# A change to a kernel

A Trainium2 kernel in raw Bass. Each change is traced through the code before it is run; then its result is given, and at the end why.

## The inputs

From the reference program:

~~~python
D_MODEL = 1024
BATCH = 1
SEQ = 256
DEPTH = 2
HEAD_DIM = 64
CONV_CH = 512
CONV_K = 3
FOX_HEADS = 8
FOX_WIDTH = FOX_HEADS * HEAD_DIM
EVEN_IN = 3 * CONV_CH + 3 * FOX_WIDTH + FOX_HEADS
Q_BLOCK = 128
NSA_GROUPS = 4
NSA_HPG = 4
NSA_HEADS = NSA_GROUPS * NSA_HPG
NSA_WIDTH = NSA_HEADS * HEAD_DIM
NSA_KV = NSA_GROUPS * HEAD_DIM
CMP_LEN = 32
CMP_STRIDE = 16
SLC_LEN = 64
SLC_TOPN = 16
WINDOW = 512
SLC_QCHUNK = 16
ODD_IN = NSA_WIDTH + 6 * NSA_KV + 3 * NSA_HEADS
REL_BUCKETS = 32
REL_MAX_DIST = 128
PEER_HEADS = 8
PEER_NKEYS = 128
PEER_EXPERTS = PEER_NKEYS * PEER_NKEYS
PEER_QDIM = 128
PEER_TOPK = 16
PEER_CHUNK = 128
N_EVEN = (DEPTH + 1) // 2
N_ODD = DEPTH // 2
EPS = 1e-6
NEG_INF = -1e30
FORCE_SCORE = 1e6
N_HEADS = D_MODEL // HEAD_DIM
SWA_Q_HEADS = N_HEADS // 2
SWA_KV_HEADS = max(1, SWA_Q_HEADS // 4)
MOBA_HEADS = N_HEADS - SWA_Q_HEADS
SWA_WIDTH = SWA_Q_HEADS * HEAD_DIM
SWA_KV_WIDTH = SWA_KV_HEADS * HEAD_DIM
MOBA_WIDTH = MOBA_HEADS * HEAD_DIM
def setup_inputs(seed=0):
    out = dict(first_inputs(seed))
    for name, value in second_inputs(seed + 1).items():
        if name != "x":
            out[name + "_2"] = value
    return out
def setup_inputs(seed=0):
    import zlib
    import numpy as np
    out = dict(_drawn_inputs(seed))
    spreads = {}
    factors = {'ada_b': 3.166,
     'even_q_g': 8.0,
     'even_k_g': 8.0,
     'odd_b_gate': 48.79,
     'odd_q_g': 8.0,
     'odd_k_g': 8.0,
     'odd_cmp_pos': 4.393,
     'ada_b_2': 2.764,
     'mix_b_in_2': 5.7,
     'attn_sinks_2': 4.736,
     'group_gain_2': 8.207,
     'rel_table': 4.234}
    for name, (base, spread) in spreads.items():
        noise = np.random.default_rng([zlib.crc32(name.encode()), seed]).standard_normal(out[name].shape)
        drawn = base * np.exp(spread * noise) if base else spread * noise
        out[name] = jnp.asarray(drawn.astype(out[name].dtype))
    for name, factor in factors.items():
        out[name] = (out[name] * factor).astype(out[name].dtype)
    return out
~~~

## The kernel

This version passes the check below. Parts that the changes do not touch are left out, as marked.

~~~python
import math
from contextlib import ExitStack
import numpy as np
import concourse.bass as bass
from concourse import mybir
F32 = mybir.dt.float32
F32R = mybir.dt.float32r
U32 = mybir.dt.uint32
ALU = mybir.AluOpType
ACT = mybir.ActivationFunctionType
AX = mybir.AxisListType
P = 128
S = 256
TT = S // P
D = 1024
KD = D // P
# ... lines 17 to 24 left out
FF = 2816
NF = FF // P
NE = 128
# ... lines 28 to 46 left out
NVEC = 30
# ... lines 48 to 71 left out
FFN_UNITS = 3 * NF
HYB_UNITS = 2 + 16 + 8
HYB_SPLIT = 12 + 8
PHASES = ["mix0", "peer0", "mix1", "peer1", "ffn0", "hyb0", "ffn1", "ffn2", "hyb1", "ffn3"]
_SIZE = {"mix0": MIX0_UNITS, "mix1": MIX1_UNITS, "peer": PEER_UNITS, "ffn": FFN_UNITS, "hyb": HYB_UNITS}
def phase_units(name):
    return _SIZE[name] if name in _SIZE else _SIZE[name[:-1]]
def program(nc, xT, par, tab, vrow, cond, ada, stream, out):
# ... lines 80 to 82 left out
    for ph in phases:
# ... lines 84 to 90 left out
    for ph in PHASES:
        split0[ph] = nsplit
        nsplit += {"p": 2 * NE - NPLAIN, "f": 3 * NF, "h": HYB_SPLIT, "m": 0}[ph[0]]
    xhi0, xlo0 = {}, {}
    xhis = xlos = 0
    for ph in PHASES:
# ... lines 97 to 99 left out
    norm_no = {"mix0": 0, "peer0": 1, "mix1": 2, "peer1": 3}
    k = 4
    for ph in PHASES[4:]:
        norm_no[ph] = k
        k += 2
    with ExitStack() as ctx:
        place = {}
        def sb(name, shape, dt=F32):
            place[name] = -(-nc.sbuf_base // 32) * 32
            return ctx.enter_context(nc.sbuf_tensor(name, shape, dt))
        def over(name, other, shape, at=0, dt=F32R):
            return nc.alloc_sbuf_tensor_at(name, shape, dt, offset=place[other] + 4 * at)
        def sem(name):
# ... lines 113 to 118 stand in the diff
        hT = sb("hT", [P, KD, S])
        ring = sb("ring", [P, SLOTS, UNIT])
        mods = sb("mods", [P, NVEC, KD])
        prm = sb("prm", [P, NPAR])
# ... lines 123 to 129 stand in the diff
        pick = sb("pick", [P, 7, NE])
        flat = arena[:].rearrange("p a b -> p (a b)")
# ... lines 132 to 137 left out
        def pc(name, i=0, n=None):
            a, w = COL[name]
            return prm[:, a + i:a + i + (w - i if n is None else n)]
        ident, ones, bd, iota = pc("ident"), pc("ones"), pc("bd"), pc("iota")
        eps = small[:, 0:1]
        sq = cut(KD * S).rearrange("p (a b) -> p a b", a=KD)
# ... lines 144 to 160 left out
        assert og_at % 8 == 0 and late_at % 8 == 0 and late_at >= og_at + 2 * KD * S and late_at >= sum_at + 2 * NF * S
# ... lines 162 to 175 left out
        rows = cut(4).rearrange("p (a b) -> p a b", a=2)
# ... lines 177 to 200 left out
        ada_start = cut(FIRST * D).rearrange("p (a n) -> p a n", a=FIRST)
        assert used[0] <= ffn_at
        adaw = score[:].rearrange("p a g n -> p (a g n)").rearrange("p (a n) -> p a n", a=SLOTS)
        cond_late = hT[:].rearrange("p a b -> p (a b)")[:, 0:D]
        used[0] = end_at
        cond_ffn = cut(D)
        ada_ffn = cut(SLOTS * D).rearrange("p (a n) -> p a n", a=SLOTS)
        used[0] = sum_at
        hparts = over("hidden_parts", "arena", [P, 2, NF, S], sum_at)
        cut(2 * NF * S)
# ... lines 211 to 213 left out
        r_si = sb("r_si", [P, 16, TOPK], U32)
        r_sif = pick[:, 2:4, :].rearrange("p a b -> p (a b)").rearrange("p (g k) -> p g k", g=16)
        r_cv = pick[:, 4, :].rearrange("p (g k) -> p g k", g=PH)
        r_ci = sb("r_ci", [P, PH, TOPK], U32)
        r_ab = sb("r_ab", [P, 2, NE], U32)
        r_abf = pick[:, 5:7, :]
        r_out = sb("r_out", [P, TT, 3, NE])
        r_outT = sb("r_outT", [P, 3, S])
# ... lines 222 to 243 left out
        ysb = flat[:, NE * S - TT * D:].rearrange("p (t n) -> p t n", t=TT)
        pq = stat
        xt = x[:].rearrange("p a b -> p (a b)").rearrange("p (t d) -> p t d", t=TT)
# ... lines 247 to 253 stand in the diff
        o_root, o_inv = tok[:, 20:24], tok[:, 24:28]
        passed = sem("passed")
# ... lines 256 to 321 left out
        og_sum = sem("og_sum")
        og_std = sem("og_std")
# ... lines 324 to 331 stand in the diff
        y_rooted = sem("y_rooted")
        x_squared = sem("x_squared")
        x_halved = sem("x_halved")
# ... lines 335 to 375 left out
            return PHASES.index(ph) >= 4
        def row_no(ph):
            return PHASES.index(ph) - 3
        def row_of(ph):
            return arow[:, 1 if ph.startswith("hyb") else 0, :]
        def piece_of(a, k):
            return a[:, k // 2, k % 2 * 512:(k % 2 + 1) * 512]
        def hx(kt):
            return ps[4 + kt // 2][:, kt % 2 * S:(kt % 2 + 1) * S]
        def next_hyb(ph):
            i = PHASES.index(ph) + 1
            return PHASES[i] if i < len(PHASES) and PHASES[i].startswith("hyb") else None
# ... lines 388 to 409 left out
        def wait_unit(pe, unit, it=0, per=0):
# ... lines 411 to 416 left out
        def parts_of(unit, n):
            if n in (split0["ffn0"] - 2, split0["ffn0"] - 1):
                return late[:, n % 2, :], low_of(unit)
            if n in (split0["ffn1"] + 2, split0["ffn2"] + 2, split0["ffn3"] + 2):
                return spare[:], low_of(unit)
            extra = late if n >= split0["ffn0"] else early
            four = n >= split0["ffn0"] or any(0 <= n - split0[ph] < DIRECT - NPLAIN for ph in ("peer0", "peer1"))
            return (extra if four and n % 4 >= 2 else whi)[:, n % 2, :], low_of(unit)
        def wait_used(eng, unit, it=0, per=0):
# ... lines 426 to 431 left out
        def _(sp):
            sp.dma_start(cond_early, cond[0:1, 0:D].to_broadcast([P, D])).then_inc(c_in, 16)
# ... lines 434 to 469 left out
        def _(pe):
# ... lines 471 to 490 left out
            def products_first(banks, unit, n, x_from, h_from):
# ... lines 492 to 505 left out
                for e, (out, (hi, lo)) in enumerate(zip(banks, parts)):
# ... lines 507 to 511 left out
            def products_t(bank, unit, n=P, it=0, per=0, brow=None):
                w = slot_of(unit)
                wait_unit(pe, unit, it, per)
                for tt in range(TT):
# ... lines 516 to 519 left out
                    if brow is not None:
                        mm = pe.matmul(out, ones[0:1, :], brow, start=False, stop=True)
                mm.then_inc(unit_done, 1)
            def busy(k, bank=ps[3]):
                for _ in range(k):
                    pe.matmul(bank[:, 0:P], ones, ones, start=True, stop=True)
            def sum_two(no, q):
                pe.wait_ge(sq_ready, 4 * no + q + 1)
                for kt in (2 * q, 2 * q + 1):
                    mm = pe.matmul(ps[0][:, 0:S], ones, sq[:, kt, :], start=(kt == 0), stop=(kt == KD - 1))
                if q == 3:
                    mm.then_inc(ss_ready, 1)
# ... lines 532 to 543 stand in the diff
                    for kt in range(KD):
                        mm = pe.matmul(hx(kt)[:, tt * P:(tt + 1) * P], xt[:, tt, kt * P:(kt + 1) * P], stat[:, tt, 0:P],
                                       start=True, stop=True)
# ... lines 547 to 550 left out
            def finish(unit, n, banks, lhs):
                parts = [parts_of(unit + e, n + e) for e in range(2)]
                for tt in range(TT):
                    toks = slice(tt * P, (tt + 1) * P)
                    for b in range(2):
                        cols = slice(b * 512, (b + 1) * 512)
                        for e, (hi, lo) in enumerate(parts):
# ... lines 558 to 567 left out
            def scores(g, k, inst):
# ... lines 569 to 575 left out
                else:
                    row = inst.get("row")
                    for tt in range(TT):
                        out = bank[:, 0:P] if tt == 0 else bank[:, P:TW]
                        n = P * (tt + 1)
                        mm = pe.matmul(out, inst["q"][h, tt * P:(tt + 1) * P], inst["k"][h, 0:n],
                                       start=True, stop=row is None)
                        if row is not None:
                            mm = pe.matmul(out, ones[0:1, :], row(n), start=False, stop=True)
# ... lines 585 to 618 left out
            def spread(unit, n, f):
                hi, lo = parts_of(unit, n)
                pe.wait_ge(wlo_ready, n + 1)
                for tt in range(TT):
                    toks = slice(tt * P, (tt + 1) * P)
                    for c, (part, w) in enumerate(((0, hi), (0, lo), (1, hi))):
                        for b in range(2):
                            mm = pe.matmul(ps[4 + 2 * tt + b][:, :], hparts[:, part, f, toks], w[:, b * 512:(b + 1) * 512],
                                           start=f == 0 and c == 0, stop=False)
                mm.then_inc(unit_done, 1)
# ... lines 629 to 643 left out
            def mix0(u):
# ... lines 645 to 675 left out
                insts = [dict(half=f, kind="full", q=qs_all[:, r], k=ks[:, r], begins=True, ends=True, last=f == 1,
                              v=[v_sb[:, 2 * r + b, f * HD:f * HD + HD] for b in range(2)],
                              row=lambda n, hd=2 * r + f: cumrow[0:1, hd, 0:n]) for r in range(4) for f in range(2)]
# ... lines 679 to 861 left out
            def hyb(ph, l, u):
# ... lines 863 to 917 left out
                for grp in range(2):
                    for tt in range(TT):
                        for kt in range(4):
                            mm = pe.matmul(ps[3][:, 2 * grp + tt:2 * grp + tt + 1], sq[:, 4 * grp + kt, tt * P:(tt + 1) * P],
                                           ones[:, 0:1], start=(kt == 0), stop=(kt == 3))
# ... lines 923 to 930 left out
            def ffn(ph, no, u):
                n = split0[ph]
                def column(c, it):
                    pe.wait_ge(ffn_h, it * 4 + (NF * no + c + 1))
# ... lines 935 to 937 left out
                pe.wait_ge(ffn_h, NF * no + 2)
                products_first([ps[w][:, 0:S] for w in range(3)], u, n, xlo0[ph], KD * norm_no_h[ph])
                products_split(ps[3][:, 0:S], u + 3, n + 3, xparts[:, 0], xparts[:, 1])
                with pe.Fori(0, NF // 4) as i:
# ... lines 942 to 959 stand in the diff
                keys = pc("keys", l * NE, NE)
                def query(hd):
# ... lines 962 to 1013 left out
                for k in range(DIRECT, DIRECT + BEFORE):
                    if k == DIRECT + 2:
                        for tt in range(TT):
                            pe.wait_ge(route_ready, TT * l + tt + 1)
                            for w, out in enumerate((ps[4][:, 0:S], route_j, route_g)):
                                mm = pe.transpose(out[:, tt * P:(tt + 1) * P], r_out[:, tt, w, :], ident)
# ... lines 1020 to 1034 left out
                ends = 8 if l else 4
                with pe.Fori(0, (NE - ends) // 4 - 1) as i:
                    for k in range(4, 8):
# ... lines 1038 to 1048 stand in the diff
                                                      x[:, kt, tt * P:(tt + 1) * P], ident)
                            mm.then_inc(x_turned, 1)
# ... lines 1051 to 1060 left out
                for b in range(2):
                    pe.wait_ge(y_act, b + 1)
                    pe.wait_ge(y_dve, b + 1)
                    for k in range(4 * b, 4 * b + 4):
                        for tt in range(TT):
                            c0 = (k % 2) * S + tt * P
                            mm = pe.transpose(ps[k // 2][:, c0:c0 + P], ysb[:, tt, k * P:(k + 1) * P], ident)
# ... lines 1068 to 1070 left out
            for ph in phases:
                if late_phase(ph):
                    turn_x(PHASES.index(ph) - 4, ps[0] if phases[phases.index(ph) - 1].startswith("hyb") else ps[3])
                elif ph != "peer1":
                    sum_squares(norm_no[ph])
                if ph != "mix0" and not late_phase(ph):
                    busy(13, ps[4])
                if ph == "mix0":
                    pe.wait_ge(tab_ready, 1)
                    for a, name in enumerate(("rel", "rel2")):
# ... lines 1081 to 1088 left out
                elif ph == "mix1":
                    mix1(u)
                elif ph.startswith("peer"):
                    peer(ph, int(ph[-1]), u)
                elif ph.startswith("ffn"):
                    ffn(ph, int(ph[-1]), u)
                else:
                    hyb(ph, int(ph[-1]), u)
        @block.scalar
        def _(act):
            def high(unit, n, it=0, per=0):
                hi, _ = parts_of(unit, n)
                wait_unit(act, unit, it, per)
                nc.scalar.copy(hi, raw_of(unit)).then_inc(whi_ready, 1)
            def have(func):
                act.drain()
                nc.scalar.activation(small[:, 30:31], eps, func)
            def norm_in(no, ph):
                i = phases.index(ph)
                have(ACT.Sqrt)
                for q in range(4):
                    if i:
                        act.wait_ge(x_ready, KD * (i - 1) + 2 * q + 2)
                    nc.scalar.activation(sq[:, 2 * q:2 * q + 2, :], x[:, 2 * q:2 * q + 2, :], ACT.Square).then_inc(sq_ready, 1)
                act.wait_ge(ss_ready, no + 1)
                nc.scalar.activation(stat[:, 0], ps[0][:, 0:S], ACT.Sqrt, bias=eps, scale=1.0 / D).then_inc(std_ready, 1)
                if ph.startswith("peer"):
                    have(ACT.Gelu_apprx_tanh)
            def shift(ph, vec):
                n = norm_no_h[ph]
                for kt in range(KD):
                    act.wait_ge(mid_ready, KD * n + kt + 1)
                    nc.scalar.activation(hT[:, kt, :], hT[:, kt, :], ACT.Identity, bias=mods[:, vec, kt:kt + 1]).then_inc(h_ready, 1)
            def turned_in(ph):
                no = PHASES.index(ph) - 4
                for kt in range(KD):
                    act.wait_ge(hx_ready, 4 * no + kt // 2 + 1)
                    out = xparts[:, 0, kt, :] if ph.startswith("ffn") else hT[:, kt, :]
                    nc.scalar.activation(out, hx(kt), ACT.Identity, bias=mods[:, vec_of(ph), kt:kt + 1],
# ... lines 1128 to 1138 stand in the diff
            def x_rooted_of(ph, tt):
                no = PHASES.index(ph) - 3
                act.drain()
                act.wait_ge(x_halved, TT * no + tt + 1)
                nc.scalar.activation(x_root[:, tt:tt + 1], x_sum[:, 2 * tt + 1:2 * tt + 2], ACT.Sqrt,
                                     bias=x_half[:, tt:tt + 1], scale=1.0 / D).then_inc(x_rooted, 1)
            def norm_out(ph, unit_last):
                no = PHASES.index(ph) - 4
                more = ph != phases[-1]
                def y_square(k):
                    if ph.startswith("hyb"):
                        act.wait_ge(y_mixed, 4 * int(ph[-1]) + k + 1)
                        y = piece_of(yt, k)
                    else:
                        if k < 3:
                            act.wait_ge(y_bank, 3 * row_no(ph) + k + 1)
# ... lines 1155 to 1158 left out
                def y_rooted_of(tt):
                    act.drain()
                    act.wait_ge(y_halved, TT * no + tt + 1)
                    nc.scalar.activation(y_root[:, tt:tt + 1], y_sum[:, 2 * tt + 1:2 * tt + 2], ACT.Sqrt,
                                         bias=y_half[:, tt:tt + 1], scale=1.0 / D).then_inc(y_rooted, 1)
# ... lines 1164 to 1182 left out
            def head_norm(c, bank, n=S, b=0, sums=ps[3]):
                nc.scalar.activation(hsq[:, 0:n], bank[:, 0:n], ACT.Square).then_inc(hn_sq, 1)
                act.wait_ge(hn_ss, c + 1)
                nc.scalar.activation(hstd[:, b, 0:n], sums[:, 0:n], ACT.Sqrt, bias=eps, scale=1.0 / HD).then_inc(hn_std, 1)
# ... lines 1187 to 1213 left out
            def mix0(u):
# ... lines 1215 to 1235 left out
                def conv(r):
# ... lines 1237 to 1239 left out
                    nc.scalar.copy(ccs, ps[(3 * r) % 2][:, 0:S]).then_inc(conv_c, 1)
# ... lines 1241 to 1251 left out
            def mix1(u):
# ... lines 1253 to 1282 left out
                def filled(j):
                    if j < 4:
                        wait_used(act, u + j)
                        nc.scalar.copy(kcv[:, j, :], ps[2 + j % 2][:, 0:S]).then_inc(kv_raw, 1)
# ... lines 1287 to 1303 left out
                    elif j == 16:
                        act.wait_ge(cmp_mm, 2)
                        nc.scalar.copy(vc_sb[0:NCMP, :, :], ps[3][0:NCMP, 0:2 * P].rearrange("p (a b) -> p a b", a=2)).then_inc(cmp_vc, 1)
                    elif j in (23, 27):
# ... lines 1308 to 1311 left out
                        nc.scalar.activation(sq[:, 2 * p:2 * p + 2, :], raw, ACT.Square).then_inc(hn_sq, 1)
# ... lines 1313 to 1327 left out
            def hyb(ph, l, u):
                n = split0[ph]
                act.drain()
                for q in range(4):
                    nc.scalar.copy(xparts[:, 0, 2 * q:2 * q + 2, :], hT[:, 2 * q:2 * q + 2, :]).then_inc(xhi_ready, 1)
# ... lines 1333 to 1335 left out
                nc.scalar.copy(v_sb[:, 2:4, :], ps[2][:, 0:S].rearrange("p (a b) -> p a b", a=2)).then_inc(v_ready, 1)
                wait_used(act, u + 2)
                nc.scalar.copy(v_sb[:, 0:2, :], ps[0][:, 0:S].rearrange("p (a b) -> p a b", a=2)).then_inc(v_ready, 1)
# ... lines 1339 to 1343 left out
                def gained(r):
# ... lines 1345 to 1347 left out
                    nc.scalar.activation(sq[:, chunk, :], oT[:, chunk, :], ACT.Square).then_inc(osq_ready, 1)
                for i in range(4):
# ... lines 1350 to 1362 left out
                    if i < 3:
                        wait_used(act, b + 3)
                        e = 4 * ((i + 1) % 2)
                        nc.scalar.copy(v_sb[:, e:e + 2, :], ps[0][:, 0:S].rearrange("p (a b) -> p a b", a=2)).then_inc(v_ready, 1)
# ... lines 1367 to 1376 left out
                have(ACT.Sqrt)
# ... lines 1378 to 1382 left out
                nc.scalar.activation(o_root, ps[3][:, 0:4], ACT.Sqrt, bias=eps, scale=1.0 / 512).then_inc(og_std, 1)
# ... lines 1384 to 1390 left out
            def ffn(ph, no, u):
# ... lines 1392 to 1395 left out
                def column(c, it=0, per=0, seen=0):
# ... lines 1397 to 1404 left out
                    act.wait_ge(ffn_h, seen + (NF * no + c + 3))
                    nc.scalar.copy(hparts[:, 0, seen + c, :], hid[:, c % 2, :]).then_inc(hhi_ready, 1)
                with act.Fori(0, NF // 4) as i:
                    for c in range(4):
                        column(c, i, 8, i * 4)
                for c in range(NF - 2, NF):
                    column(c)
                u, n = u + 2 * NF, n + 2 * NF
                with act.Fori(0, 2) as i:
                    for e in range(8):
                        wait_used(act, u + e, i, 8)
                        high(u + e + 3, n + e + 3, i, 8)
# ... lines 1417 to 1427 stand in the diff
                    if hd >= 2:
                        act.wait_ge(ps_ready, PH * l + hd - 1)
                    nc.scalar.copy(pq[:, hd % 2, :], ps[hd % 2][:, 0:S]).then_inc(pq_ready, 1)
                    act.wait_ge(ps_ready, PH * l + hd + 1)
                    for half in range(2):
                        c = nc.scalar.copy(score[:, :, 2 * hd + half, :],
# ... lines 1434 to 1438 left out
                for q in range(4):
                    nc.scalar.copy(xhi[:, 2 * q:2 * q + 2, :], hT[:, 2 * q:2 * q + 2, :]).then_inc(xhi_ready, 1)
# ... lines 1441 to 1458 left out
                for j in range(DIRECT):
                    gelu(j)
                    if j in EXP_AFTER:
# ... lines 1462 to 1464 left out
                        have(ACT.Gelu_apprx_tanh)
# ... lines 1466 to 1476 left out
                def activations_high(j, slot):
                    nc.scalar.copy(ahi[:, slot, :], arena[:, j, :]).then_inc(ahi_ready, 1)
# ... lines 1479 to 1502 left out
                        high(u + e + 2, n + e + 2, i, 4)
                for k in range(NE - ends, NE - 2):
# ... lines 1505 to 1512 stand in the diff
                            have(ACT.Sqrt)
                        e = k - NE + 6
                        c = nc.scalar.copy(piece_of(xt, e), ps[e][:, :])
# ... lines 1516 to 1531 left out
                for b in range(2):
                    nc.scalar.copy(ysb[:, 0, b * 512:(b + 1) * 512], ps[4 + b][:]).then_inc(y_act, 1)
# ... lines 1534 to 1537 left out
            for ph in phases:
                if late_phase(ph):
                    turned_in(ph)
                else:
                    norm_in(norm_no[ph], ph)
                    if ph == "mix0":
                        act.wait_ge(ada_read, 2)
                    shift(ph, vec_of(ph))
# ... lines 1546 to 1548 left out
                elif ph == "mix1":
                    mix1(u)
                elif ph.startswith("peer"):
                    peer(ph, int(ph[-1]), u)
                elif ph.startswith("ffn"):
                    ffn(ph, int(ph[-1]), u)
                else:
                    hyb(ph, int(ph[-1]), u)
# ... lines 1557 to 1560 left out
        def _(dve):
# ... lines 1562 to 1566 left out
            def norm_low(ph, xl, xh, freed=None):
                for q in range(4):
                    if freed is not None and q < 3:
                        dve.wait_ge(h_free, freed + q + 1)
                    elif freed is not None:
# ... lines 1572 to 1575 left out
            def norm_in(ph, vec, gain):
                V.scalar_tensor_tensor(out=acol[:], in0=mods[:, vec + 1, :], scalar=1.0, in1=gain, op0=ALU.add, op1=ALU.mult)
                if ph != "mix0":
                    dve.wait_ge(std_ready, norm_no[ph] + 1)
                    V.reciprocal(stat[:, 1], stat[:, 0])
                dve.drain()
                for kt in range(KD):
                    V.scalar_tensor_tensor(out=hT[:, kt, :], in0=x[:, kt, :], scalar=acol[:, kt:kt + 1], in1=stat[:, 1],
                                           op0=ALU.mult, op1=ALU.mult).then_inc(mid_ready, 1)
            def gain_of(ph):
# ... lines 1586 to 1600 stand in the diff
            def x_halved_of(ph, tt):
                no = PHASES.index(ph) - 3
                halved(x_half[:, tt:tt + 1], x_sum[:, 2 * tt:2 * tt + 1], x_squared, 4 * no + 2 * tt + 1, x_halved)
            def x_scaled_of(ph, tt):
# ... lines 1605 to 1608 left out
                V.tensor_scalar(stat[:, tt, 0:P], ident, x_inv[:, tt:tt + 1], None, ALU.mult).then_inc(x_scaled, 1)
            def turned_in(ph):
                vec = vec_of(ph)
                for q in range(4):
                    dve.wait_ge(h_ready, KD * norm_no_h[ph] + 2 * q + 2)
                    for kt in (2 * q, 2 * q + 1):
                        V.tensor_scalar(hT[:, kt, :], hx(kt), acol[:, kt:kt + 1], mods[:, vec, kt:kt + 1], ALU.mult, ALU.add)
# ... lines 1616 to 1618 left out
            def y_arrived(ph, k):
                if k < 3:
                    dve.wait_ge(y_bank, 3 * row_no(ph) + k + 1)
                else:
                    wait_used(dve, start[ph] + phase_units(ph) - 1)
            def add_gated(ph):
                nxt = next_ffn(ph)
# ... lines 1626 to 1632 stand in the diff
                    V.tensor_tensor(out=piece_of(yt, k), in0=ps[Y_BANK[k // 2][k % 2]][:, :],
                                    in1=row[:, k % 2 * 512:(k % 2 + 1) * 512], op=ALU.mult)
                    dve.drain()
# ... lines 1636 to 1647 left out
            def add_normed(ph):
                no = PHASES.index(ph) - 4
                hybrid = ph.startswith("hyb")
                more = ph != phases[-1]
                row = row_of(ph)
                nxt = next_ffn(ph)
# ... lines 1654 to 1660 stand in the diff
                    y_arrived(ph, k)
                    V.scalar_tensor_tensor(out=piece_of(yt, k), in0=ps[HYB_OUT[1][k // 2][k % 2]][:, :],
                                           scalar=o_inv[:, 2 + k // 2:3 + k // 2], in1=piece_of(yt, k),
                                           op0=ALU.mult, op1=ALU.add).then_inc(y_mixed, 1)
                def gate(k):
                    if hybrid:
# ... lines 1667 to 1670 left out
                    V.tensor_tensor(out=piece_of(gated, k), in0=y, in1=row[:, k % 2 * 512:(k % 2 + 1) * 512], op=ALU.mult)
# ... lines 1672 to 1677 left out
                def add(k):
                    V.scalar_tensor_tensor(out=piece_of(xt, k), in0=piece_of(gated, k), scalar=y_inv[:, k // 2:k // 2 + 1],
                                           in1=piece_of(xt, k), op0=ALU.mult, op1=ALU.add).then_inc(x_ready, 2)
                if hybrid:
# ... lines 1682 to 1723 left out
            def add_plain(ph, vec):
# ... lines 1725 to 1729 left out
                for n in range(KD):
                    if turned:
                        dve.wait_ge(y_turned, 4 * int(ph[-1]) + n // 2 + 1)
                    V.scalar_tensor_tensor(out=x[:, n, :], in0=y_of(n, 0 if turned else 4), scalar=mods[:, vec + 2, n:n + 1], in1=x[:, n, :],
                                           op0=ALU.mult, op1=ALU.add).then_inc(x_ready, 1)
                dve.drain()
            def head_norm(c, out, bank, gcol, n=S, b=0):
# ... lines 1737 to 1740 left out
                V.scalar_tensor_tensor(out=out, in0=bank[:, 0:n], scalar=gcol, in1=hrec[:, 0:n],
                                       op0=ALU.mult, op1=ALU.mult).then_inc(hn_out, 1)
# ... lines 1743 to 1792 left out
            def ada_take(v, c):
                dve.drain()
                V.tensor_tensor(out=mods[:, v, :], in0=vsum[:, c, :],
                                in1=pc("adab").rearrange("p (v k) -> p v k", v=NVEC)[:, v, :], op=ALU.add).then_inc(ada_read, 1)
# ... lines 1797 to 1801 left out
            def mix0(u):
# ... lines 1803 to 1811 left out
                V.scalar_tensor_tensor(out=ftmp[0:8, 1, :], in0=ftmp[0:8, 0, :], scalar=-1.0, in1=ftmp[0:8, 0, :],
                                       op0=ALU.mult, op1=ALU.min).then_inc(logf_ready, 1)
# ... lines 1814 to 1834 left out
                V.tensor_tensor_scan(cum[0:8, :], ftmp[0:8, 2, :], ftmp[0:8, 1, :], 0.0, ALU.mult, ALU.add).then_inc(cum_ready, 1)
# ... lines 1836 to 1838 left out
                def conv_mid(r):
                    dve.wait_ge(conv_c, r + 1)
                    wait_used(dve, u + 3 * r + 1)
                    V.tensor_tensor(out=u_pad[:, 2:S + 2], in0=ps[(3 * r + 1) % 2][:, 0:S], in1=ccs, op=ALU.mult).then_inc(conv_u, 1)
# ... lines 1843 to 1851 left out
                def conv_end(r):
                    dve.drain()
                    wait_used(dve, u + 3 * r + 2)
                    V.tensor_tensor(out=oT[:, r, :], in0=ps[(3 * r + 2) % 2][:, 0:S], in1=conv_t[:, 0, :],
                                    op=ALU.mult).then_inc(conv_out, 1)
# ... lines 1857 to 1873 left out
            def mix1(u, vec):
# ... lines 1875 to 1887 left out
                V.tensor_tensor(out=gsum, in0=ps[7][:, 0:TT * 48].rearrange("p (a b) -> p a b", a=TT),
                                in1=pc("bgate").unsqueeze(1).to_broadcast([P, TT, 48]), op=ALU.add).then_inc(gate_z, 1)
# ... lines 1890 to 1930 left out
                V.tensor_scalar(g3[:, 0, :, 0], g3[:, 0, :, 0], pc("rowmask"), None, ALU.mult).then_inc(gate_ready, 1)
# ... lines 1932 to 1953 left out
            def hyb(ph, l, u):
                bcol = prm[:, COL["mixb"][0] + 13 * l:COL["mixb"][0] + 13 * l + 13]
                def project(out, bank, col, scale):
                    V.tensor_scalar(out, bank[:, 0:S], col, scale, ALU.add, ALU.mult).then_inc(q_ready, 1)
# ... lines 1958 to 1974 left out
                def gained_low(r):
                    chunk = r // 2 + 4 * (r % 2)
                    dve.wait_ge(og_ready, KD * l + r + 1)
                    V.scalar_tensor_tensor(out=og[:, 1, chunk, :], in0=oT[:, chunk, :], scalar=prm[:, g0 + chunk:g0 + chunk + 1],
                                           in1=og[:, 0, chunk, :], op0=ALU.mult, op1=ALU.subtract).then_inc(og_low, 1)
# ... lines 1980 to 2020 left out
            def ffn(ph, no, u):
                n = split0[ph]
                m = ADA_FFN + 32 * no
                for f in range(NF):
# ... lines 2025 to 2032 left out
                    dve.wait_ge(silu_ready, NF * no + f + 1)
# ... lines 2034 to 2036 left out
                    V.tensor_tensor(out=hid[:, e, :], in0=ps[2 * e + 1][:, 0:S], in1=sl[:, e, :],
                                    op=ALU.mult).then_inc(ffn_h, 1)
                    low(g + 4, k + 4)
                    dve.wait_ge(hhi_ready, NF * no + f + 1)
                    V.tensor_tensor(out=hparts[:, 1, f, :], in0=hid[:, e, :], in1=hparts[:, 0, f, :],
                                    op=ALU.subtract).then_inc(hlo_ready, 1)
                u, n = u + 2 * NF, n + 2 * NF
                for f in range(NF - 2):
                    if f < NF - 3:
                        low(u + f + 3, n + f + 3)
# ... lines 2047 to 2056 stand in the diff
                u += PH
                n = split0[ph] - NPLAIN
                steps, lows = [0], [NPLAIN + POOL_LOWS]
# ... lines 2060 to 2073 left out
                def gates(tt):
# ... lines 2075 to 2080 left out
                    V.tensor_tensor(out=e3, in0=e3, in1=r_rec.unsqueeze(2).to_broadcast([P, PH, TOPK]),
                                    op=ALU.mult).then_inc(route_ready, 1)
# ... lines 2083 to 2171 left out
                def unit_times(j, it=0, per=0):
                    dve.wait_ge(gelu_ready, it * per + (NE * l + j + 3))
                    V.tensor_tensor(out=arena[:, it * per + j, :], in0=gel_of(j), in1=arena[:, it * per + j, :],
                                    op=ALU.mult).then_inc(unit_mult, 1)
                def weigh(g, it=0, per=0):
                    dve.wait_ge(g_ready, it * per + (S // 4 * l + g + 3))
                    a = arena[:].rearrange("p j (c b t) -> p j c b t", b=GB, t=4)[:, :, it + g // GB, g % GB, :]
                    V.tensor_tensor(out=a, in0=ps[4 + g % 2][:].rearrange("p (t j) -> p j t", t=4), in1=a,
                                    op=ALU.mult).then_inc(g_read, 1)
                def columns_hot(g, it=0, per=0):
                    dve.wait_ge(hot_ready, it * per + (S // 4 * l + g + 1))
                    V.tensor_tensor(out=hot_j[:, g % 2], in0=iota.unsqueeze(1).to_broadcast([P, 4, NE]),
                                    in1=route_j.rearrange("p (c b t) -> p c b t", b=GB, t=4)[:, it + g // GB, g % GB, :]
                                    .unsqueeze(2).to_broadcast([P, 4, NE]), op=ALU.is_equal).then_inc(column_ready, 1)
# ... lines 2186 to 2232 left out
                for e in range(NE):
# ... lines 2234 to 2236 left out
                    if e >= 8 and e % 5 in (0, 2):
                        if m == EARLY + 48 * l:
                            dve.wait_ge(c_ready, 2 + l)
# ... lines 2240 to 2246 stand in the diff
                    return
                wait_used(dve, u + NE - 1)
# ... lines 2249 to 2267 left out
            V.tensor_scalar(tabs[0:32, h0:h0 + 512], tabs[0:32, h0:h0 + 512], -1.0, None, ALU.mult).then_inc(tab_ready, 1)
# ... lines 2269 to 2275 left out
            for ph in phases:
                vec = vec_of(ph)
                if not late_phase(ph):
                    norm_in(ph, vec, pc("norm", KD * norm_no[ph], KD))
                elif ph.startswith("ffn"):
# ... lines 2281 to 2284 left out
                elif ph == "mix1":
                    mix1(u, vec)
                elif ph.startswith("peer"):
                    peer(ph, int(ph[-1]), u)
                elif ph.startswith("ffn"):
                    ffn(ph, int(ph[-1]), u)
                else:
                    hyb(ph, int(ph[-1]), u)
# ... lines 2293 to 2299 left out
        def _(pool):
# ... lines 2301 to 2316 left out
            def mix1():
# ... lines 2318 to 2331 left out
                def blocks(a):
                    pool.wait_ge(kv_raw, 2 * a + 2)
                    for c in range(2):
                        src = kcv[:, 2 * a + c, :]
                        toks = bass.AP(src.tensor, src.offset, [list(src.ap[0]), [1, CMP_LEN], [16, NCMP]])
                        G.tensor_tensor(out=blk[:, a, :, c, :], in0=toks,
                                        in1=pc("pos", a * CMP_LEN, CMP_LEN).unsqueeze(2).to_broadcast([P, CMP_LEN, NCMP]),
# ... lines 2339 to 2348 left out
            def hyb(ph, l):
# ... lines 2350 to 2352 left out
                for i in range(4):
                    for e in range(2):
# ... lines 2355 to 2360 stand in the diff
                for k in range(NPLAIN, NPLAIN + POOL_LOWS):
                    low(start[ph] + PH + k, split0[ph] + k - NPLAIN)
# ... lines 2363 to 2367 left out
                for g in range(S // 4):
                    pool.wait_ge(g_ready, S // 4 * l + g + 1)
                    pool.wait_ge(column_ready, S // 4 * l + g + 1)
                    for w in range(2):
                        m = G.tensor_tensor(out=hot[:, g % 2, w, :, :], in0=hot_j[:, g % 2],
                                            in1=parts[w][:, 4 * g:4 * g + 4].unsqueeze(2).to_broadcast([P, 4, NE]), op=ALU.mult)
# ... lines 2374 to 2379 left out
                pool.dma_start(cond_late, cond[0:1, l * D:(l + 1) * D].to_broadcast([P, D])).then_inc(c_late_in, 16)
                pool.dma_start(x[:], x_home).then_inc(x_back, 16)
                pool.wait_ge(g_read, S // 4 * (l + 1) + GB)
                m = EARLY + 48 * l
                for q in range(m, m + 48):
# ... lines 2385 to 2399 stand in the diff
                    pool.dma_start(bias_rows[16 * a:16 * a + 16], erow[0:16, a, :]).then_inc(bias_written, 16)
                pool.wait_ge(bias_written, 32)
            for ph in phases:
                if ph == "mix0":
                    mix0()
                elif ph == "mix1":
                    mix1()
                elif ph.startswith("peer"):
# ... lines 2408 to 2414 stand in the diff
norm_no_h = {ph: i for i, ph in enumerate(PHASES)}
def column_units(w):
# ... lines 2417 to 2437 left out
def weight_stream(a):
# ... lines 2439 to 2444 left out
    def experts(l):
        u = a["peer_u"][l].reshape(NE, NE, KD, P).transpose(1, 3, 2, 0).reshape(NE, P, UNIT)
        v = a["peer_v"][l].reshape(NE, NE, D).transpose(1, 0, 2)
# ... lines 2448 to 2548 left out
~~~

## The check

Each version is built for the chip and then run in the instruction-level simulator with its race detector on. The run must end, and the outputs must be finite and agree with the reference within bounds. A version can fail by a data race, a semaphore race, a deadlock, NaN or inf, wrong values, a read of memory that it has not written, or a refusal by the build. The simulator fills memory that was never written with NaN and refuses most reads of bytes that still belong to an earlier tile.

## Change 1, to the kernel above

~~~diff
--- before.py
+++ after.py
@@ -113,6 +113,7 @@
             return ctx.enter_context(nc.semaphore(name))
         bias_rows = nc.dram_tensor("bias_rows", (32, 512), F32).ap()
         bias_tiles = nc.dram_tensor("bias_tiles", (32, P, TW), F32).ap()
+        gate_home = nc.dram_tensor("gate_home", (7, D), F32).ap()
         x_home = nc.dram_tensor("x_home", (P, KD, S), F32).ap()
         ps = [ctx.enter_context(nc.psum_tensor(f"ps{i}", [P, 512], F32)) for i in range(8)]
         x = sb("x", [P, KD, S])
@@ -123,7 +124,7 @@
         stat = sb("stat", [P, 2, S])
         acol = sb("acol", [P, KD])
         small = sb("small", [P, 64])
-        tok = sb("tok", [P, 32])
+        tok = sb("tok", [P, 48])
         arena = sb("arena", [P, NE, S])
         score = sb("score", [P, TT, 16, NE])
         whi = sb("unit_high", [P, 2, UNIT], F32R)
@@ -247,7 +248,7 @@
         yt = gtmp[:].rearrange("p a b -> p (a b)").rearrange("p (t d) -> p t d", t=TT)
         hyb_yt = over("turned_outputs", "score", [P, TT, D], dt=F32)
         junk = sq.rearrange("p a b -> p (a b)").rearrange("p (q n) -> p q n", q=4)
-        spread_rows = sq.rearrange("p a b -> p (a b)").rearrange("p (r k n) -> p r k n", r=2, k=KD)
+        gate_cols = tok[:, 32:48].rearrange("p (r k) -> p r k", r=2)
         spare = over("unit_high_spare", "pick", [P, UNIT])
         y_sum, y_half, y_root, y_inv = tok[:, 0:4], tok[:, 4:6], tok[:, 6:8], tok[:, 8:10]
         x_sum, x_half, x_root, x_inv = tok[:, 10:14], tok[:, 14:16], tok[:, 16:18], tok[:, 18:20]
@@ -324,8 +325,8 @@
         og_inv = sem("og_inv")
         first_mixed = sem("first_mixed")
         y_mixed = sem("y_mixed")
-        row_spread = sem("row_spread")
-        row_summed = sem("row_summed")
+        gate_made = sem("gate_made")
+        row_home = sem("row_home")
         row_ready = sem("row_ready")
         y_squared = sem("y_squared")
         y_halved = sem("y_halved")
@@ -532,12 +533,6 @@
             def sum_squares(no):
                 for q in range(4):
                     sum_two(no, q)
-            def sum_row(ph, bank):
-                pe.wait_ge(row_spread, row_no(ph) + 1)
-                for b in range(2):
-                    mm = pe.matmul(ps[bank + b][:, :], ones, spread_rows[:, bank // 2, 4 * b:4 * b + 4, :]
-                                   .rearrange("p k n -> p (k n)"), start=True, stop=True)
-                mm.then_inc(row_summed, 1)
             def turn_x(no, bank):
                 for tt in range(TT):
                     pe.wait_ge(x_scaled, TT * no + tt + 1)
@@ -942,18 +937,12 @@
                     for c in range(2, 6):
                         column(c, i)
                 u, n = u + 2 * NF, n + 2 * NF
-                for f in range(18):
+                for f in range(NF - 2):
                     pe.wait_ge(hlo_ready, NF * no + f + 1)
                     spread(u + f, n + f, f)
                 pe.wait_ge(hlo_ready, NF * (no + 1))
-                rows = [ph, next_hyb(ph)] if next_hyb(ph) else [ph]
-                for k, name in enumerate(rows):
-                    sum_row(name, 2 * k)
-                for f in range(18, NF - 2):
-                    spread(u + f, n + f, f)
                 pe.wait_ge(wlo_ready, n + NF)
                 finish(u + NF - 2, n + NF - 2, Y_BANK, lambda e, part, toks: hparts[:, part, NF - 2 + e, toks])
-                pe.wait_ge(row_ready, row_no(rows[-1]) + 1)
                 busy(12)
             def peer(ph, l, u):
                 h = lambda kt: hT[:, kt, :]
@@ -1038,11 +1027,8 @@
                         spread_t(u + k, n + k, a + k, i, 4, False, False)
                 if l:
                     for k in range(NE - 8, NE - 2):
-                        if k == NE - 8:
-                            sum_row(ph, 0)
                         if k == NE - 6:
                             pe.wait_ge(x_back, 16 * (l + 1))
-                            pe.wait_ge(row_ready, row_no(ph) + 1)
                             for kt in range(KD):
                                 for tt in range(TT):
                                     mm = pe.transpose(ps[2 * tt + kt // 4][:, kt % 4 * P:(kt % 4 + 1) * P],
@@ -1128,11 +1114,6 @@
                                          scale=acol[:, kt:kt + 1]).then_inc(h_ready, 1)
                 if ph.startswith("ffn"):
                     have(ACT.Silu)
-            def row_copy(ph, bank):
-                act.wait_ge(row_summed, row_no(ph) + 1)
-                row = row_of(ph)
-                nc.scalar.copy(row[:, 0:512], ps[bank][:, :])
-                nc.scalar.copy(row[:, 512:D], ps[bank + 1][:, :]).then_inc(row_ready, 1)
             def x_square(ph, k):
                 act.wait_ge(x_ready, KD * PHASES.index(ph) + 2 * (k + 1))
                 nc.scalar.activation(junk[:, k, :], piece_of(xt, k), ACT.Square, accum_out=x_sum[:, k:k + 1]).then_inc(x_squared, 1)
@@ -1417,11 +1398,7 @@
                 for f in range(16, NF - 3):
                     wait_used(act, u + f)
                     high(u + f + 3, n + f + 3)
-                    if f == 17:
-                        row_copy(ph, 0)
-                        if next_hyb(ph):
-                            row_copy(next_hyb(ph), 2)
-                        have(ACT.Sqrt)
+                have(ACT.Sqrt)
             def peer(ph, l, u):
                 for hd in range(PH):
                     wait_used(act, u + hd)
@@ -1505,8 +1482,6 @@
                     wait_used(act, u + k)
                     activations_high(k + 2, k % 2)
                     high(u + k + 2, n + k + 2)
-                    if l and k == NE - 8:
-                        row_copy(ph, 0)
                     if l and k >= NE - 6:
                         if k == NE - 6:
                             act.wait_ge(x_turned, 1)
@@ -1586,15 +1561,11 @@
                 vec = vec_of(ph)
                 V.scalar_tensor_tensor(out=acol[:], in0=mods[:, vec + 1, :], scalar=1.0,
                                        in1=pc("pre", KD * ((norm_no[ph] - 4) // 2), KD), op0=ALU.add, op1=ALU.mult)
-            def row_columns(col, r):
-                V.tensor_tensor(out=spread_rows[:, r], in0=ident.unsqueeze(1).to_broadcast([P, KD, P]),
-                                in1=col.unsqueeze(2).to_broadcast([P, KD, P]), op=ALU.mult).then_inc(row_spread, 1)
-            def gate_columns(ph, r):
-                V.scalar_tensor_tensor(out=acol[:], in0=mods[:, vec_of(ph) + 2, :], scalar=1.0 if ph.startswith("hyb") else 0.5,
-                                       in1=pc("post", KD * ((norm_no[ph] - 4) // 2), KD), op0=ALU.mult, op1=ALU.mult)
-                dve.drain()
-                row_columns(acol[:], r)
-                dve.drain()
+            def gate_columns(ph):
+                hybrid = ph.startswith("hyb")
+                V.scalar_tensor_tensor(out=gate_cols[:, int(hybrid)], in0=mods[:, vec_of(ph) + 2, :], scalar=1.0 if hybrid else 0.5,
+                                       in1=pc("post", KD * ((norm_no[ph] - 4) // 2), KD), op0=ALU.mult,
+                                       op1=ALU.mult).then_inc(gate_made, 1)
             def halved(out, sums, semaphore, count, signal):
                 dve.wait_ge(semaphore, count)
                 V.tensor_scalar(out, sums, 1.0 / D, EPS, ALU.mult, ALU.add).then_inc(signal, 1)
@@ -1626,7 +1597,7 @@
                 for k in range(2):
                     low(start[nxt] + k, split0[nxt] + k)
                 row = row_of(ph)
-                dve.wait_ge(row_ready, row_no(ph) + 1)
+                dve.wait_ge(row_ready, 16 * (row_no(ph) + 1))
                 dve.wait_ge(xt_ready, 1)
                 def gated(k):
                     y_arrived(ph, k)
@@ -1654,7 +1625,7 @@
                 gated = hyb_yt if hybrid else yt
                 for k in range(2 if nxt else 0):
                     low(start[nxt] + k, split0[nxt] + k)
-                dve.wait_ge(row_ready, row_no(ph) + 1)
+                dve.wait_ge(row_ready, 16 * (row_no(ph) + 1))
                 def mix(k):
                     if k == 0:
                         dve.wait_ge(first_mixed, int(ph[-1]) + 1)
@@ -2047,10 +2018,10 @@
                     if no < 3 and f % 5 in (1, 3, 4):
                         ada_next(m, cond_ffn)
                         m += 1
-                    if f == 5:
-                        gate_columns(ph, 0)
-                    if f == 10 and next_hyb(ph):
-                        gate_columns(next_hyb(ph), 1)
+                    if f == 0:
+                        gate_columns(ph)
+                        if next_hyb(ph):
+                            gate_columns(next_hyb(ph))
                     if f == 12 and ph != phases[-1]:
                         gain_of(phases[phases.index(ph) + 1])
             def peer(ph, l, u):
@@ -2240,7 +2211,6 @@
                         ada_next(m, cond_late)
                         m += 1
                     if l and e == NE - 20:
-                        row_columns(mods[:, vec_of(ph) + 2, :], 0)
                         gain_of(next_ffn(ph))
                 assert m == EARLY + 48 * (l + 1)
                 if l:
@@ -2355,6 +2325,12 @@
                         pool.wait_ge(o_read, i * 2 + (e + pair0[ph] - 1))
                         for f in range(2):
                             bias(e, f, i + (16 + 4 * f) if e == 0 else i * 2 + (24 + f))
+            def row_out(ph, col):
+                row = gate_home[row_no(ph):row_no(ph) + 1, :]
+                pool.dma_start(row.rearrange("a (k p) -> p (a k)", p=P), col, allow_slow_non_contiguous=True).then_inc(row_home, 16)
+            def row_in(ph):
+                pool.wait_ge(row_home, 16 * (row_no(ph) + 1))
+                pool.dma_start(row_of(ph), gate_home[row_no(ph):row_no(ph) + 1, :].to_broadcast([P, D])).then_inc(row_ready, 16)
             def peer(ph, l):
                 pool.wait_ge(x_ready, KD * phases.index(ph))
                 pool.dma_start(x_home, x[:]).then_inc(x_saved, 16)
@@ -2385,15 +2361,31 @@
                     if q >= m + SLOTS:
                         pool.wait_ge(ada_used, q - SLOTS + 1)
                     pool.dma_start(adaw[:, q % SLOTS], ada[q]).then_inc(ada_late[q % SLOTS], 16)
+                if l:
+                    row_out(ph, mods[:, vec_of(ph) + 2, :])
+                    row_in(ph)
             def ffn(ph, no):
                 if no == 0:
                     pool.wait_ge(x_ready, KD * phases.index(ph))
                     pool.dma_start(cond_ffn, cond[0:1, D:2 * D].to_broadcast([P, D])).then_inc(c_late_in, 16)
                 m = ADA_FFN + 32 * no
-                for q in range(m, m + 32):
+                rows = [ph, next_hyb(ph)] if next_hyb(ph) else [ph]
+                for q in range(m, m + (32 if no < 3 else 0)):
                     if q >= ADA_FFN + SLOTS:
                         pool.wait_ge(ada_used, q - SLOTS + 1)
                     pool.dma_start(ada_ffn[:, q % SLOTS], ada[q]).then_inc(ada_late[q % SLOTS], 16)
+                    if q == m + 25:
+                        rows_out(rows)
+                    if q == m + 28:
+                        for name in rows:
+                            row_in(name)
+                if no == 3:
+                    rows_out(rows)
+                    row_in(ph)
+            def rows_out(rows):
+                for name in rows:
+                    pool.wait_ge(gate_made, row_no(name))
+                    row_out(name, gate_cols[:, int(name.startswith("hyb"))])
             def bias_out():
                 pool.wait_ge(tab_ready, 2)
                 for a in range(2):
@@ -2408,7 +2400,7 @@
                     peer(ph, int(ph[-1]))
                 elif ph.startswith("hyb"):
                     hyb(ph, int(ph[-1]))
-                elif ph != "ffn3":
+                else:
                     ffn(ph, int(ph[-1]))
 def vec_of(ph):
     return 3 * PHASES.index(ph)
~~~

### Trace

1. Hunks, in order.
- New DRAM tensor `gate_home` (7, D).
- `tok` grows from 32 to 48 columns.
- `spread_rows` (a view of `sq`) gives way to `gate_cols = tok[:, 32:48]`, shape [P, 2, 8].
- `row_spread` and `row_summed` become `gate_made` and `row_home`; `row_ready` turns from a compute count into a DMA count.
- PE: `sum_row` goes, the two `spread` loops of `ffn` merge, and the `row_ready` waits in `ffn` and `peer` go.
- ACT: `row_copy` goes; `have(ACT.Sqrt)` moves behind the loop.
- DVE: `gate_columns` writes `gate_cols` and increments `gate_made`; `row_ready` waits are scaled by 16; the calls move to `f == 0`; `row_columns` goes from `peer`.
- Pool: new `row_out`, `row_in`, `rows_out`; `ffn3` now runs `ffn`.

2. Row numbers. `row_no = PHASES.index(ph) - 3` gives peer1 0, ffn0 1, hyb0 2, ffn1 3, ffn2 4, hyb1 5, ffn3 6. Seven rows fit `gate_home`. `gate_made` counts: ffn0 1, hyb0 2, ffn1 3, ffn2 4, hyb1 5, ffn3 6. `rows_out` waits `gate_made >= row_no(name)`, which is exactly these counts, from one engine. The loop `range(m, m + 32)` reaches `m + 25` and `m + 28` for no < 3, and no == 3 has its own branch. Every row is sent and fetched once.

3. peer1, row 0. `row_out(ph, mods[:, vec_of(ph) + 2, :])` reads `mods[:, 11, :]`, since `vec_of` is 3 * 3 = 9. The writer of `mods` is DVE's `ada_take`: `V.tensor_tensor(out=mods[:, v, :], ...).then_inc(ada_read, 1)`. The removed reader, `row_columns`, ran on DVE at `e == NE - 20`. The new reader is a Pool DMA with no wait of its own. Is the write ordered before it? Pool's last waits are `g_read >= S // 4 * (l + 1) + GB` and `ada_used >= q - SLOTS + 1` up to `q = m + 47`, with `m = EARLY + 48`. With `NVEC = 30` and `ADA_FFN + 32 * no` for three ffn phases, 96 units come late and 96 come in the two peer phases. If each vector takes 8 units, 240 - 192 leaves EARLY = 48, so vectors 0 to 5 come early, 6 to 11 in peer0 and 12 to 17 in peer1. Vector 11 is then written in peer0, ahead of DVE increments in peer1 that Pool waits on. The EARLY line is left out, so this stays an inference; it points to an ordered read.

4. peer1, `row_in`. It waits `row_home >= 16`, and only one DMA has been issued on that semaphore, so the wait means row 0 landed. It then writes `arow[:, 0, :]` and brings `row_ready` to 16, which `add_gated` awaits as 16 * (0 + 1). The definition of `arow` is left out, so what it aliases cannot be checked. `row_copy` wrote it at ACT's `k == NE - 8`; the DMA now comes near DVE's last `ada_next` calls, a similar point without the same waits.

5. ffn0, `row_home`. `rows = ["ffn0", "hyb0"]`. At `q == m + 25`, `rows_out` issues:
- wait `gate_made >= 1`, DMA of `gate_cols[:, 0]` to row 1, `row_home` +16;
- wait `gate_made >= 2`, DMA of `gate_cols[:, 1]` to row 2, `row_home` +16.
No wait on `row_home` lies between them, and DVE makes both columns back to back at `f == 0`. The semaphore stands at 16 and ends at 48. At `q == m + 28`, `row_in("ffn0")` waits `row_home >= 16 * (1 + 1) = 32` and reads row 1. Does 32 prove that row 1 landed? The Trainium skill, "DMA: Bandwidth & Descriptors", states that on SWDGE all 16 engines each post +1 independently. It adds that when two DMAs in flight share one semaphore, the later DMA's early completions can fill a count before the earlier DMA has landed. Here 32 can be 16 + 8 from row 1 + 8 from row 2, or 16 + all of row 2. The waits between `m + 25` and `m + 28` are on `ada_used`, which says nothing about these DMAs. The wait at 32 can be met by different increments, and the read of `gate_home` row 1 behind it is not ordered after its write. The second wait, `>= 48`, needs both DMAs complete and is exact.

6. ffn0, `row_ready`. The two `row_in` calls issue two DMAs, into `arow[:, 0]` and `arow[:, 1]`, both `.then_inc(row_ready, 16)`, the second behind a wait on `row_home` only. The semaphore stands at 16. `add_normed("ffn0")` waits `row_ready >= 32` and reads `arow[:, 0]`; `add_normed("hyb0")` waits 48. The wait at 32 is again below the count of both DMAs, and comes later, at the end of the phase. The passing `bias_out` shows the sound form: two DMAs on `bias_written` and one wait for the full 32.

7. Later trips. ffn1 has one row: `row_home` 48 to 64, wait 64, exact; `row_ready` wait 64, exact. ffn2 repeats the pair: `row_home` goes 64 to 96 with a wait at 80, and `row_ready` likewise at 80. ffn3 waits `gate_made >= 6`, then 112 on both semaphores, with a single DMA each.

8. Reuse of `gate_cols`. DVE rewrites `gate_cols[:, 0]` in ffn1 after `add_normed("hyb0")` waited `row_ready >= 48`, which follows `row_home >= 48`, so both earlier reads are done. ffn2 writes after the wait at 64, ffn3 after 96. These overwrites are ordered.

9. Reuse of `arow`. `row_in("ffn1")` follows `gate_made >= 3`, incremented by DVE after its `add_normed("ffn0")` reads of `arow[:, 0]`, with drains and waits between. `row_in("hyb1")` follows `gate_made >= 5`, after hyb0's reads. The order is carried by `gate_made`.

10. Removed waits. PE's `row_ready` wait kept `busy(12)` on `ps[3]` and the transposes into `ps[0..3]` away from `row_copy`'s PSUM reads; those reads are gone with it. `pe.wait_ge(hlo_ready, ...)` now covers f = 0 to 19 with counts `NF * no + f + 1`, below the total `NF * (no + 1)` awaited next. `gate_columns` lost its drains, but its output is read only by Pool behind `gate_made`. `mods[:, vec + 2]` is now read at `f == 0`: for ffn2, hyb1's vector 26 would arrive in units 208 to 215, inside ffn1's range 176 to 207 only up to vector 25. On the step 3 inference, vector 26 arrives in the first 8 units of ffn2, before `m + 32`, but its position against the second loop's `f == 0` depends on lines left out (2025 to 2036).

11. Operands. The store `"a (k p) -> p (a k)"` has 1024 four-byte descriptors and carries `allow_slow_non_contiguous=True`; both DMAs are fp32 between SBUF and DRAM. `tok` grows by 64 bytes a partition.

12. Weighing. peer1's single-DMA steps are exact. The first fault shown by printed lines is the wait `row_home >= 32` in ffn0, which two unordered DMAs can fill; it stands in the code on every schedule. The unordered read of `gate_home` row 1 follows from it and comes after the wait, and the `row_ready >= 32` wait comes later still. An earlier data race on `arow` or `mods` in peer1 is possible but rests on omitted lines. The version is expected to stop with a semaphore race in ffn0.

Verdict before the run: it fails with a semaphore race (chance of passing: 14 in 100).

### Result

The version failed with a semaphore race.

~~~text
SemaphoreRace: Pool (I-18986) waits for semaphore $200 row_home >= 32, which can be met by Pool (I-18976) (incremented it to 32) and also by Pool (I-18978) (incremented it to 48): on hardware the wait may pass after either.
~~~

## Trying a fix

Step 5 found this fault: Pool's wait row_home >= 32 is the one for ffn0, and I-18976 and I-18978 are the stores of rows 1 and 2, raising it to 32 and 48 with nothing between them. Step 6's row_ready pair has the same form and gets the same cure.

~~~diff
--- before.py
+++ after.py
@@ -2331,4 +2331,6 @@
             def row_in(ph):
                 pool.wait_ge(row_home, 16 * (row_no(ph) + 1))
+                if row_no(ph):
+                    pool.wait_ge(row_ready, 16 * row_no(ph))
                 pool.dma_start(row_of(ph), gate_home[row_no(ph):row_no(ph) + 1, :].to_broadcast([P, D])).then_inc(row_ready, 16)
             def peer(ph, l):
@@ -2386,4 +2388,5 @@
                 for name in rows:
                     pool.wait_ge(gate_made, row_no(name))
+                    pool.wait_ge(row_home, 16 * row_no(name))
                     row_out(name, gate_cols[:, int(name.startswith("hyb"))])
             def bias_out():
~~~

Each store now starts only after all earlier stores have landed, and each fetch only after all earlier fetches. The increment to 48 therefore follows those counted by the wait for 32, on both semaphores. Rows 1 to 6 wait for 16 to 96, which earlier DMAs supply without help from DVE, so no deadlock is added. What remains is a hidden race on arow in peer1 or a mods vector read too early, both resting on left-out lines. Chance of passing: 74 in 100.

The patched version passed the check.

The run confirms that the simulator accepts the new waits; the two hunks ran together, so neither is proven alone, and the patched version was not run on a chip. The words "with nothing between them" are too strong: Pool's wait on `gate_made` for row 2 stands between the two stores, but no wait on `row_home` does. The patch cures the fault but adds more order than needed: the paired stores write different rows of `gate_home` and the paired fetches fill different rows of `arow`, yet each pair loses its overlap. Waiting for the pair's full count would also do: 48 on `row_home` before the first fetch of `ffn0`, and 48 on `row_ready` before DVE reads its row. The pairs of `ffn2` would be covered in the same way, by 96 on both semaphores.

## Why change 1 failed

The deciding rule is the skill's, "DMA: Bandwidth & Descriptors": each engine posts its own +1, so on a shared semaphore a later DMA can fill a count meant for an earlier one. A chip could therefore broadcast row 1 before it has landed (not run).

Before the change no DMA carried a row: ACT's `row_copy` raised `row_ready` by 1 for each row, in its own program order, behind `row_summed`, which PE raised in its own order.

The trace in hindsight. The forecast was right, and step 5 decided it. One clause of step 5 is false: "16 + all of row 2". By the same page of the skill, all 16 engines post on SWDGE and an engine's +1 lands only after its earlier writes, so all of row 2's increments imply all of row 1's. The split of 8 and 8 stands.

Step 10's unit count holds on its own inference: with 8 units a vector the first late unit is 48 + 96 = 144, `ffn1` covers vectors 22 to 25, and vector 26 falls in the first 8 units of `ffn2`.

Steps 3, 4 and 10 rested on left-out lines or the guessed `EARLY`. The patched version keeps those `mods` and `arow` accesses and passed, which settles them for the simulator only. Step 6's `row_ready` wait was never reported by a run; the first fault stopped the failing version, and the patched version orders that pair too.

To carry over. When a change lets two DMAs be in flight on one semaphore, list every wait on it and compare each with the total that may have been issued when it passes. A wait below that total proves neither DMA complete, unless the later DMA is issued only after the earlier one's full count.
